# A change to a kernel

A Trainium2 kernel in Tile for eight cores. Each change is traced through the code before it is run; then its result is given, and at the end why.

## The inputs

From the reference program:

~~~python
D_MODEL = 2048
BATCH = 1
SEQ = 512
DEPTH = 1
HEAD_DIM = 128
N_HEADS = D_MODEL // HEAD_DIM
DIFF_HEADS = N_HEADS // 4
FOX_HEADS = (N_HEADS - DIFF_HEADS) // 2
SB_HEADS = N_HEADS - DIFF_HEADS - FOX_HEADS
DIFF_QK_DIM = HEAD_DIM // 2
FOX_W = FOX_HEADS * HEAD_DIM
SB_W = SB_HEADS * HEAD_DIM
DIFF_W = DIFF_HEADS * HEAD_DIM
DIFF_QK_W = DIFF_HEADS * 2 * DIFF_QK_DIM
MIX_W = FOX_W + SB_W + DIFF_W
SPLIT_SIZES = (FOX_W, FOX_W, FOX_W, FOX_W,
               SB_W, SB_W, SB_W, SB_W,
               DIFF_QK_W, DIFF_QK_W, DIFF_W, DIFF_W,
               FOX_HEADS)
VALUE_COLS = (False, False, True, False,
              False, False, True, False,
              False, False, True, False,
              False)
IN_W = sum(SPLIT_SIZES)
Q_BLOCK = 128
DEEPNORM_ALPHA = (2 * DEPTH) ** 0.25
DEEPNORM_BETA = (8 * DEPTH) ** -0.25
LN_EPS = 1e-5
SUBLN_EPS = 1e-5
NEG_INF = -1e30
kernel_name = "hybrid_fox_stickbreak_diffattn_deepnorm"
def setup_float32(seed: int = 0) -> dict:
    key = jax.random.key(0)
    ks = jax.random.split(key, 8)
    x = jax.random.normal(ks[0], (BATCH, SEQ, D_MODEL), jnp.float32)
    col_scale = jnp.concatenate([
        jnp.full((n,), DEEPNORM_BETA if is_v else 1.0, jnp.float32)
        for n, is_v in zip(SPLIT_SIZES, VALUE_COLS)])
    w_in = jax.random.normal(ks[1], (DEPTH, D_MODEL, IN_W), jnp.float32) * (D_MODEL ** -0.5) * col_scale
    b_f = jax.random.uniform(ks[2], (DEPTH, FOX_HEADS), jnp.float32, 1.0, 5.0)
    diff_lambda = 0.1 * jax.random.normal(ks[3], (DEPTH, 4, DIFF_QK_DIM), jnp.float32)
    diff_subln_g = 1.0 + 0.02 * jax.random.normal(ks[4], (DEPTH, HEAD_DIM), jnp.float32)
    w_out = jax.random.normal(ks[5], (DEPTH, MIX_W, D_MODEL), jnp.float32) * (MIX_W ** -0.5) * DEEPNORM_BETA
    ln_g = 1.0 + 0.02 * jax.random.normal(ks[6], (DEPTH, D_MODEL), jnp.float32)
    ln_b = 0.02 * jax.random.normal(ks[7], (DEPTH, D_MODEL), jnp.float32)
    return {"x": x, "w_in": w_in, "b_f": b_f, "diff_lambda": diff_lambda,
            "diff_subln_g": diff_subln_g, "w_out": w_out, "ln_g": ln_g, "ln_b": ln_b}
def setup_float32(seed=0):
    import zlib
    import numpy as np
    out = dict(_drawn_inputs(seed))
    spreads = {}
    factors = {'b_f': 26.68, 'diff_lambda': 8.0, 'diff_subln_g': 32.197, 'ln_g': 7.761, 'ln_b': 7.89}
    for name, (base, spread) in spreads.items():
        noise = np.random.default_rng([zlib.crc32(name.encode()), seed]).standard_normal(out[name].shape)
        drawn = base * np.exp(spread * noise) if base else spread * noise
        out[name] = __import__('jax').numpy.asarray(drawn.astype(out[name].dtype))
    for name, factor in factors.items():
        out[name] = (out[name] * factor).astype(out[name].dtype)
    return out
def setup_inputs():
    return {k: jnp.asarray(v).astype(jnp.bfloat16) for k, v in setup_float32(0).items()}
~~~

## The kernel

This version passes the check below.

~~~python
import math
import numpy as np
import concourse.bass as bass
from concourse import mybir
BF = mybir.dt.bfloat16
F32 = mybir.dt.float32
ALU = mybir.AluOpType
ACT = mybir.ActivationFunctionType
AX = mybir.AxisListType
GROUPS = [list(range(8))]
CORES = ("core_a", "core_b", "hbm")
BIG = 1e30
ALPHA = 2.0 ** 0.25
LAM_INIT = 0.8 - 0.6 * math.exp(0.0)
def input_shard_spec():
    return {
        "w_out": (None, None, CORES),
        "ln_g": (None, CORES),
        "ln_b": (None, CORES),
    }
def kernel(tc, ins, outs):
    nc = tc.nc
    out = outs[0]
    x = ins["x"][0]
    w_in = ins["w_in"][0]
    pid = nc.partition_id()
    kind_idx = (pid * 11) >> 5
    def within(v, hi):
        return nc.s_assert_within(v, 0, hi, skip_runtime_bounds_check_because="pid is in range(8)")
    slopes = nc.inline_tensor(
        np.array([[0, 0]] * 6 + [[2.0 ** -2, 2.0 ** -4], [2.0 ** -6, 2.0 ** -8]], dtype=np.float32), name="slopes")
    from contextlib import ExitStack
    with ExitStack() as es:
        cp = es.enter_context(tc.sbuf_pool(name="const", bufs=1))
        wk = es.enter_context(tc.sbuf_pool(name="work", bufs=3))
        pp = es.enter_context(tc.psum_pool(name="ps", bufs=8))
        def bank(dt=F32):
            return pp.tile([128, 512 if dt == F32 else 1024], dt, name="bank", tag="bank")
        wv = w_in.rearrange("(k p) c -> p k c", p=128)
        xv = x.rearrange("(a p) d -> p a d", p=128)
        xT = cp.tile([128, 16, 512], BF, name="xT")
        chunks = [(0, 2), (2, 4), (4, 8), (8, 12), (12, 16)]
        wg = cp.tile([128, 16, 258], BF, name="wg")
        wqk = cp.tile([128, 16, 2, 256], BF, name="wqk")
        wvv = cp.tile([128, 16, 256], BF, name="wvv")
        wo = cp.tile([128, 16, 256], BF, name="wo")
        xres = cp.tile([128, 4, 256], BF, name="xres")
        lng = cp.tile([128, 256], BF, name="lng")
        lnb = cp.tile([128, 256], BF, name="lnb")
        bfb = cp.tile([128, 2], BF, name="bfb")
        slp = cp.tile([128, 2], F32, name="slp")
        lpb = cp.tile([128, 4, 64], BF, name="lpb")
        sgb = cp.tile([128, 128], BF, name="sgb")
        base = pid * 256 + kind_idx * 2304
        step = 768 - (kind_idx >> 1) * 256
        cols = [within(base + step * s_ if s_ else base, 8192 - 256) for s_ in range(4)]
        p3 = pid & 3
        fcol = (p3 - ((p3 + 1) >> 2)) * 2
        def xload(k0, k1):
            nc.sync.dma_start_transpose(out=xT[:, k0:k1, :], in_=x[:, k0 * 128:k1 * 128])
        def wload(eng, k0, k1):
            ks = slice(k0, k1)
            for s_ in range(2):
                eng.dma_start(out=wqk[:, ks, s_, :], in_=wv[:, ks, bass.ds(cols[s_], 256)])
            eng.dma_start(out=wg[:, ks, 0:256], in_=wv[:, ks, bass.ds(cols[3], 256)])
        xload(0, 2)
        xload(2, 4)
        wload(nc.scalar, 0, 2)
        xload(4, 8)
        wload(nc.scalar, 2, 4)
        xload(8, 12)
        nc.scalar.dma_start(out=wg[:, :, 256:258], in_=wv[:, :, bass.ds(within(fcol + 8192, 8196), 2)])
        wload(nc.scalar, 4, 8)
        xload(12, 16)
        wload(nc.scalar, 8, 12)
        wload(nc.sync, 12, 16)
        nc.sync.dma_start(out=wvv[:], in_=wv[:, :, bass.ds(cols[2], 256)])
        nc.sync.dma_start(out=bfb[:], in_=ins["b_f"][0:1, bass.ds(within(fcol, 4), 2)].to_broadcast([128, 2]))
        nc.sync.dma_start(out=slp[:], in_=slopes[bass.ds(within(pid, 7), 1), :].to_broadcast([128, 2]))
        nc.sync.dma_start(out=lpb[:].rearrange("p a b -> p (a b)"), in_=ins["diff_lambda"].rearrange("o a b -> o (a b)").to_broadcast([128, 256]))
        nc.sync.dma_start(out=sgb[:], in_=ins["diff_subln_g"][0:1, :].to_broadcast([128, 128]))
        nc.sync.dma_start(out=wo[:], in_=ins["w_out"][0].rearrange("(k p) c -> p k c", p=128))
        nc.sync.dma_start(out=xres[:], in_=xv[:, :, bass.ds(within(pid * 256, 1792), 256)])
        nc.sync.dma_start(out=lng[:], in_=ins["ln_g"][0:1, :].to_broadcast([128, 256]))
        nc.sync.dma_start(out=lnb[:], in_=ins["ln_b"][0:1, :].to_broadcast([128, 256]))
        ident = cp.tile([128, 128], BF, name="ident")
        identf = cp.tile([128, 128], F32, name="identf")
        nc.gpsimd.memset(identf[:], 1.0)
        nc.gpsimd.affine_select(out=identf[:], in_=identf[:], compare_op=ALU.is_equal, fill=0.0, base=0, pattern=[[-1, 128]], channel_multiplier=1)
        nc.vector.tensor_copy(ident[:], identf[:])
        mqk = cp.tile([128, 128], BF, name="mqk")
        nc.gpsimd.memset(mqk[:], 0.0)
        nc.gpsimd.affine_select(out=mqk[:], in_=mqk[:], compare_op=ALU.is_ge, fill=BIG, base=0, pattern=[[-1, 128]], channel_multiplier=1)
        m01 = cp.tile([128, 128], BF, name="m01")
        nc.gpsimd.memset(m01[:], 1.0)
        nc.gpsimd.affine_select(out=m01[:], in_=m01[:], compare_op=ALU.is_gt, fill=0.0, base=0, pattern=[[1, 128]], channel_multiplier=-1)
        mkq = cp.tile([128, 128], BF, name="mkq")
        nc.gpsimd.memset(mkq[:], 0.0)
        nc.gpsimd.affine_select(out=mkq[:], in_=mkq[:], compare_op=ALU.is_gt, fill=-BIG, base=0, pattern=[[1, 128]], channel_multiplier=-1)
        ntri = cp.tile([128, 128], BF, name="ntri")
        nc.gpsimd.memset(ntri[:], -1.0)
        nc.gpsimd.affine_select(out=ntri[:], in_=ntri[:], compare_op=ALU.is_ge, fill=0.0, base=0, pattern=[[-1, 128]], channel_multiplier=1)
        nones = cp.tile([128, 128], BF, name="nones")
        nc.vector.memset(nones[:], -1.0)
        sel = cp.tile([2, 2, 128], F32, name="sel")
        nc.gpsimd.memset(sel[:], -1.0)
        nc.gpsimd.affine_select(out=sel[:], in_=sel[:], compare_op=ALU.is_equal, fill=0.0, base=0, pattern=[[-1, 2], [0, 128]], channel_multiplier=1)
        ones2 = cp.tile([2, 512], F32, name="ones2")
        nc.vector.memset(ones2[:], 1.0)
        zero = cp.tile([128, 512], BF, name="zero")
        nc.vector.memset(zero[:], 0.0)
        epsc = cp.tile([128, 1], F32, name="epsc")
        nc.vector.memset(epsc[:], 1e-5)
        mine = [cp.tile([128, 2, 128], BF, name=f"mine{j}") for j in range(4)]
        allo = [cp.tile([128, 8, 2, 128], BF, name=f"allo{j}") for j in range(4)]
        st = [cp.tile([128, 6], F32, name=f"st{j}") for j in range(4)]
        allst = [cp.tile([128, 8, 6], F32, name=f"allst{j}") for j in range(4)]
        fin = [cp.tile([128, 256], BF, name=f"fin{j}") for j in range(4)]
        allfin = [cp.tile([128, 8, 256], BF, name=f"allfin{j}") for j in range(4)]
        def arm(cc, kind):
            sems = cc.sems
            npd = 2 if kind == "diff" else 1
            qs = {"fox": -(128 ** -0.5), "sb": 128 ** -0.5, "diff": -(64 ** -0.5)}[kind]
            warm = bank()
            for _ in range(10):
                nc.tensor.matmul(warm[:], zero[:, 0:128], zero[:], start=True, stop=True)
            qk = {(s_, h): bank() for h in range(2) for s_ in range(2)}
            gps = {}
            ng = 258 if kind == "fox" else 256
            def gmm(a, k):
                nc.tensor.matmul(gps[a][:, 0:ng], xT[:, k, a * 128:(a + 1) * 128], wg[:, k, 0:ng], start=k == 0, stop=k == 15)
            for a in range(2):
                gps[a] = bank()
            for k in range(20):
                if k < 16:
                    for (s_, h), t in qk.items():
                        nc.tensor.matmul(t[:], wqk[:, k, s_, h * 128:(h + 1) * 128], xT[:, k, :], start=k == 0, stop=k == 15)
                if k >= 4:
                    for a in range(2):
                        gmm(a, k - 4)
            qT, kT = [], []
            for h in range(2):
                qT.append(wk.tile([128, 512], BF, name=f"qT{h}", bufs=1))
                kT.append(wk.tile([128, 512], BF, name=f"kT{h}", bufs=1))
                nc.scalar.mul(qT[h][:], qk[0, h][:], qs)
                nc.vector.tensor_copy(kT[h][:], qk[1, h][:])
            Bb = [wk.tile([128, 512], F32, name=f"B{h}", bufs=1) for h in range(2)]
            if kind == "fox":
                crow = wk.tile([2, 512], F32, name="crow", bufs=1)
            if kind == "diff":
                it = wk.tile([128, 512], F32, name="it", bufs=1)
                nc.gpsimd.iota(it[:], pattern=[[1, 512]], base=0, channel_multiplier=0, allow_small_or_imprecise_dtypes=True)
                for h in range(2):
                    nc.gpsimd.tensor_scalar(out=Bb[h][:], in0=it[:], scalar1=slp[:, h:h + 1], scalar2=-1.0, op0=ALU.mult, op1=ALU.mult)
                pr = wk.tile([128, 2, 64], F32, name="pr", bufs=1)
                lpv = lpb[:].rearrange("p (a b) d -> p a b d", b=2)
                nc.vector.tensor_mul(pr[:], lpv[:, :, 0, :], lpv[:, :, 1, :])
                ls = wk.tile([128, 2], F32, name="ls", bufs=1)
                nc.vector.tensor_reduce(out=ls[:], in_=pr[:], axis=AX.X, op=ALU.add)
                nc.scalar.activation(ls[:], ls[:], ACT.Exp)
                nlam = wk.tile([128, 1], F32, name="nlam", bufs=1)
                nc.vector.tensor_scalar(out=nlam[:], in0=ls[:, 0:1], scalar1=ls[:, 1:2], scalar2=-1.0, op0=ALU.subtract, op1=ALU.mult)
                nc.vector.tensor_scalar(out=nlam[:], in0=nlam[:], scalar1=-LAM_INIT, scalar2=None, op0=ALU.add)
                sg8 = wk.tile([128, 2, 128], F32, name="sg8", bufs=1)
                for h in range(2):
                    nc.vector.tensor_scalar(out=sg8[:, h, :], in0=sgb[:], scalar1=0.5 * (1.0 - LAM_INIT), scalar2=None, op0=ALU.mult)
            def forget(half):
                u = wk.tile([128, 2, 2], F32, name="u", bufs=2)
                for j in range(2):
                    nc.vector.scalar_tensor_tensor(out=u[:, j, :], in0=gps[2 * half + j][:, 256:258], scalar=-1.0, in1=bfb[:], op0=ALU.mult, op1=ALU.subtract)
                uf = u[:].rearrange("p a b -> p (a b)")
                au = wk.tile([128, 4], F32, name="au", bufs=2)
                nc.vector.tensor_scalar(out=au[:], in0=uf, scalar1=40.0, scalar2=None, op0=ALU.min)
                nc.scalar.activation(au[:], au[:], ACT.Exp)
                nc.scalar.activation(au[:], au[:], ACT.Ln, bias=1.0)
                sp = wk.tile([128, 4], F32, name="sp", bufs=2)
                nc.vector.tensor_max(sp[:], uf, au[:])
                rps = bank()
                for j in range(2):
                    nc.tensor.transpose(rps[0:2, j * 128:(j + 1) * 128], sp[:, 2 * j:2 * j + 2], identf[:])
                hs = slice(256 * half, 256 * half + 256)
                nc.vector.tensor_tensor_scan(out=crow[:, hs], data0=ones2[:, 0:256], data1=rps[0:2, 0:256], initial=crow[:, 255:256] if half else 0.0, op0=ALU.mult, op1=ALU.add)
                bps = bank()
                for h in range(2):
                    nc.tensor.matmul(bps[:, 256 * h:256 * h + 256], sel[:, h, :], crow[:, hs], start=True, stop=True, skip_group_check=True)
                    nc.scalar.copy(Bb[h][:, hs], bps[:, 256 * h:256 * h + 256])
            gs = wk.tile([128, 4, 256], F32, name="gs", bufs=1)
            def silu(a):
                th = wk.tile([128, 256], F32, name="th", bufs=2)
                nc.scalar.activation(th[:], gps[a][:, 0:256], ACT.Tanh, scale=0.5)
                nc.vector.scalar_tensor_tensor(out=gs[:, a, :], in0=th[:], scalar=1.0, in1=gps[a][:, 0:256], op0=ALU.add, op1=ALU.mult)
                if kind == "diff":
                    nc.gpsimd.tensor_mul(gs[:, a, :], gs[:, a, :], sg8[:].rearrange("p a b -> p (a b)"))
            vs = wk.tile([128, 4, 256], BF, name="vs", bufs=1)
            def vproj(a):
                ps = bank()
                for k in range(16):
                    nc.tensor.matmul(ps[:, 0:256], xT[:, k, a * 128:(a + 1) * 128], wvv[:, k, :], start=k == 0, stop=k == 15)
                nc.vector.tensor_copy(vs[:, a, :], ps[:, 0:256])
            def gproj(a):
                gps[a] = bank()
                for k in range(16):
                    gmm(a, k)
            U = {}
            def S(u):
                h, i = u % 2, u // 2
                n = 128 * (i + 1)
                qsl = slice(i * 128, (i + 1) * 128)
                if kind == "sb":
                    z = bank()
                    for kb in range(i + 1):
                        nc.tensor.matmul(z[:, kb * 128:(kb + 1) * 128], kT[h][:, kb * 128:(kb + 1) * 128], qT[h][:, qsl], start=True, stop=True, skip_group_check=True)
                    e = wk.tile([128, 512], F32, name="L", bufs=4)
                    nc.vector.tensor_scalar(out=e[:, 0:n], in0=z[:, 0:n], scalar1=40.0, scalar2=None, op0=ALU.min)
                    nc.scalar.activation(e[:, 0:n], e[:, 0:n], ACT.Exp)
                    nc.scalar.activation(e[:, 0:n], e[:, 0:n], ACT.Ln, bias=1.0)
                    U[u] = (z, e)
                    return
                Ps = []
                den = wk.tile([128, 2], F32, name="den", bufs=4)
                for c in range(npd):
                    dsl = slice(c * 64, (c + 1) * 64) if kind == "diff" else slice(0, 128)
                    s = bank()
                    nc.tensor.matmul(s[:, 0:n], qT[h][dsl, qsl], kT[h][dsl, 0:n], start=True, stop=False, skip_group_check=True)
                    nc.tensor.matmul(s[:, n - 128:n], ident[:], mqk[:], start=False, stop=True, skip_group_check=True)
                    L = wk.tile([128, 512], F32, name="L", bufs=4)
                    mn = wk.tile([128, 1], F32, name="mn", bufs=4)
                    nc.vector.tensor_tensor_reduce(L[:, 0:n], s[:, 0:n], Bb[h][:, 0:n], 1.0, 3.0e38, ALU.add, ALU.min, mn[:])
                    P = wk.tile([128, 512], BF, name="P", bufs=6)
                    nc.scalar.activation(P[:, 0:n], L[:, 0:n], ACT.Exp, bias=mn[:], scale=-1.0, accum_out=den[:, c:c + 1])
                    Ps.append(P)
                U[u] = (Ps, den)
            def M(u):
                h, i = u % 2, u // 2
                n = 128 * (i + 1)
                if kind == "sb":
                    z, e = U[u]
                    sp = wk.tile([128, 512], BF, name="spb", bufs=3)
                    nc.vector.tensor_max(sp[:, 0:n], z[:, 0:n], e[:, 0:n])
                    nc.vector.tensor_mul(sp[:, n - 128:n], sp[:, n - 128:n], m01[:])
                    U[u] = (z, sp)
                    return
                Ps, den = U[u]
                rd = wk.tile([128, 2], F32, name=f"rd{u}", bufs=1)
                nc.vector.reciprocal(rd[:, 0:npd], den[:, 0:npd])
                A = Ps[0]
                if kind == "diff":
                    r1 = wk.tile([128, 1], F32, name="r1", bufs=2)
                    nc.vector.scalar_tensor_tensor(out=r1[:], in0=rd[:, 1:2], scalar=nlam[:], in1=den[:, 0:1], op0=ALU.mult, op1=ALU.mult)
                    A = wk.tile([128, 512], BF, name="A", bufs=3)
                    nc.vector.scalar_tensor_tensor(out=A[:, 0:n], in0=Ps[1][:, 0:n], scalar=r1[:], in1=Ps[0][:, 0:n], op0=ALU.mult, op1=ALU.add)
                U[u] = (A, rd)
            def T(u):
                h, i = u % 2, u // 2
                n = 128 * (i + 1)
                pt = wk.tile([128, 512], BF, name="pt", bufs=5)
                if kind == "sb":
                    z, sp = U[u]
                    nc.tensor.matmul(z[:, n - 128:n], ident[:], mkq[:], start=False, stop=False, skip_group_check=True)
                    nc.tensor.matmul(z[:, 0:n], ntri[:], sp[:, 0:n], start=False, stop=i == 0, skip_group_check=True)
                    for k2 in range(1, i + 1):
                        for kb in range(k2):
                            nc.tensor.matmul(z[:, kb * 128:(kb + 1) * 128], nones[:], sp[:, k2 * 128:(k2 + 1) * 128], start=False, stop=k2 == i, skip_group_check=True)
                    nc.scalar.activation(pt[:, 0:n], z[:, 0:n], ACT.Exp)
                    U[u] = (pt, None)
                    return
                A, rd = U[u]
                tp = bank(BF)
                for kb in range(i + 1):
                    nc.tensor.transpose(tp[:, kb * 128:(kb + 1) * 128], A[:, kb * 128:(kb + 1) * 128], ident[:])
                nc.scalar.copy(pt[:, 0:n], tp[:, 0:n])
                U[u] = (pt, rd)
            OG = {}
            def PV(i):
                op = bank()
                og = wk.tile([128, 256], BF, name="og")
                for h in range(2):
                    pt, rd = U[2 * i + h]
                    for kb in range(i + 1):
                        nc.tensor.matmul(op[:, h * 128:(h + 1) * 128], pt[:, kb * 128:(kb + 1) * 128], vs[:, kb, h * 128:(h + 1) * 128], start=kb == 0, stop=kb == i, skip_group_check=True)
                if kind == "sb":
                    nc.vector.scalar_tensor_tensor(out=og[:], in0=op[:, 0:256], scalar=0.5, in1=gs[:, i, :], op0=ALU.mult, op1=ALU.mult)
                for h in range(2):
                    hs = slice(h * 128, (h + 1) * 128)
                    pt, rd = U[2 * i + h]
                    if kind == "fox":
                        rh = wk.tile([128, 1], F32, name="rh", bufs=4)
                        nc.vector.tensor_scalar(out=rh[:], in0=rd[:, 0:1], scalar1=0.5, scalar2=None, op0=ALU.mult)
                        nc.vector.scalar_tensor_tensor(out=og[:, hs], in0=op[:, hs], scalar=rh[:], in1=gs[:, i, hs], op0=ALU.mult, op1=ALU.mult)
                    elif kind == "diff":
                        sq = wk.tile([128, 128], F32, name="sq")
                        ss = wk.tile([128, 1], F32, name="ss", bufs=4)
                        nc.scalar.activation(sq[:], op[:, hs], ACT.Square, scale=rd[:, 0:1], accum_out=ss[:])
                        nc.scalar.activation(ss[:], ss[:], ACT.Ln, scale=1.0 / 128, bias=epsc[:])
                        nc.scalar.activation(ss[:], ss[:], ACT.Exp, scale=-0.5)
                        nc.vector.tensor_mul(ss[:], ss[:], rd[:, 0:1])
                        nc.vector.scalar_tensor_tensor(out=og[:, hs], in0=op[:, hs], scalar=ss[:], in1=gs[:, i, hs], op0=ALU.mult, op1=ALU.mult)
                OG[i] = og
            def O(i):
                og = OG[i]
                tp = bank(BF)
                for h in range(2):
                    nc.tensor.transpose(tp[:, h * 128:(h + 1) * 128], og[:, h * 128:(h + 1) * 128], ident[:])
                nc.vector.tensor_copy(mine[i][:].rearrange("p a b -> p (a b)"), tp[:, 0:256])
                inc = cc.remote_dma_broadcast_einops(allo[i][:].rearrange("p r a b -> p r (a b)"), mine[i][:].rearrange("p a b -> p (a b)"), remote_sem=sems[i], repeat="R p f -> S p R f")
                cc.wait_inc(sems[i], inc, acquire=[allo[i][:]])
            Y = {}
            def out1(i):
                y = bank()
                for c in range(8):
                    for h in range(2):
                        nc.tensor.matmul(y[:, 0:256], allo[i][:, c, h, :], wo[:, 2 * c + h, :], start=c + h == 0, stop=c + h == 8)
                t = wk.tile([128, 256], F32, name="t", bufs=4)
                nc.vector.scalar_tensor_tensor(out=t[:], in0=xres[:, i, :], scalar=ALPHA, in1=y[:, 0:256], op0=ALU.mult, op1=ALU.add)
                nc.vector.bn_stats(st[i][:], t[:])
                inc = cc.remote_dma_broadcast_einops(allst[i][:], st[i][:], remote_sem=sems[4 + i], repeat="R p f -> S p R f")
                cc.wait_inc(sems[4 + i], inc, acquire=[allst[i][:]])
                Y[i] = t
            def out2(i):
                t = Y[i]
                ag = wk.tile([128, 2], F32, name="ag", bufs=4)
                nc.vector.bn_aggr(ag[:], allst[i][:].rearrange("p a b -> p (a b)"))
                rs = wk.tile([128, 1], F32, name="rs", bufs=4)
                nc.scalar.activation(rs[:], ag[:, 1:2], ACT.Ln, bias=epsc[:])
                nc.scalar.activation(rs[:], rs[:], ACT.Exp, scale=-0.5)
                nc.vector.scalar_tensor_tensor(out=t[:], in0=t[:], scalar=ag[:, 0:1], in1=lng[:], op0=ALU.subtract, op1=ALU.mult)
                nc.vector.scalar_tensor_tensor(out=fin[i][:], in0=t[:], scalar=rs[:], in1=lnb[:], op0=ALU.mult, op1=ALU.add)
                inc = cc.remote_dma_broadcast_einops(allfin[i][:], fin[i][:], remote_sem=sems[8 + i], repeat="R p f -> S p R f")
                cc.wait_inc(sems[8 + i], inc, acquire=[allfin[i][:]])
                if kind == "fox":
                    nc.sync.dma_start(out=out[0, i * 128:(i + 1) * 128, :].rearrange("p (r f) -> p r f", r=8), in_=allfin[i][:])
            NLE = "natural_log_exp_and_others"
            if kind == "fox":
                nc.scalar.preload_act_table_set(NLE)
                forget(0)
            else:
                silu(0)
                silu(1)
            fills = {0: lambda: gproj(2), 1: lambda: gproj(3), 2: lambda: vproj(0), 3: lambda: vproj(1), 5: lambda: vproj(2), 6: lambda: out1(0), 7: lambda: vproj(3), 8: lambda: out1(1), 10: lambda: out1(2)}
            for t in range(11):
                if t < 8:
                    S(t)
                if t >= 4 and t % 2 == 0:
                    PV((t - 4) // 2)
                if t in fills:
                    fills[t]()
                if kind == "fox":
                    if t == 1:
                        forget(1)
                    if t == 2:
                        for a in range(4):
                            silu(a)
                        nc.scalar.preload_act_table_set(NLE)
                else:
                    if t == 0:
                        silu(2)
                    if t == 1:
                        silu(3)
                        nc.scalar.preload_act_table_set(NLE)
                if 1 <= t < 9:
                    M(t - 1)
                if 2 <= t < 10:
                    T(t - 2)
                if t >= 4 and t % 2 == 0:
                    O((t - 4) // 2)
                if t == 8:
                    out2(0)
                if t == 10:
                    out2(1)
            out2(2)
            out1(3)
            out2(3)
        shared = [t[:] for t in allo + allst + allfin]
        with tc.collective(replica_groups=GROUPS, shared_outs=shared, sems=12) as cc:
            for idx in tc.Switch(kind_idx, 3):
                with tc.manual_schedule(engines={mybir.EngineType.PE, mybir.EngineType.Activation, mybir.EngineType.DVE}):
                    arm(cc, ("fox", "sb", "diff")[idx])
~~~

## The check

Each version is built for the chip and then run in the instruction-level simulator with its race detector on. The run must end, and the outputs must be finite and agree with the reference within bounds. A version can fail by a data race, a semaphore race, a deadlock, NaN or inf, wrong values, a read of memory that it has not written, or a refusal by the build. The simulator fills memory that was never written with NaN and refuses most reads of bytes that still belong to an earlier tile. Tile gives a tile its slot at its first write; tiles of one tag take their slots in the order in which the code first writes them, while other ready work may be reordered; a deadlock over slots is found when the kernel is built. The race detector takes semaphore waits and drains, with what follows from them, as order. Queue order serves between TensorE's matmuls and transposes, except in the row-tile case below; on another engine it does not order a compute instruction's write after an earlier compute instruction's read, whatever the distance. It also counts as data races, when nothing orders them, two engines on one PSUM bank and 32-partition quadrant, reads included; two matmuls from different row tiles of one tiling mode into one bank and quadrant; and two Pool instructions in which different Q7 cores both read or both write the same 16 partitions, the cores being counted from each operand's start partition. A wait on an engine's compute instruction covers its earlier compute instructions. Most reads of SBUF or PSUM bytes last written under another tensor's name are refused, padding included.

## Change 1, to the kernel above

~~~diff
--- before.py
+++ after.py
@@ -122,31 +122,89 @@
             npd = 2 if kind == "diff" else 1
             qs = {"fox": -(128 ** -0.5), "sb": 128 ** -0.5, "diff": -(64 ** -0.5)}[kind]
             warm = bank()
-            for _ in range(10):
+            for _ in range(8):
                 nc.tensor.matmul(warm[:], zero[:, 0:128], zero[:], start=True, stop=True)
             qk = {(s_, h): bank() for h in range(2) for s_ in range(2)}
-            gps = {}
+            gps = [warm] + [bank() for _ in range(3)]
             ng = 258 if kind == "fox" else 256
             def gmm(a, k):
                 nc.tensor.matmul(gps[a][:, 0:ng], xT[:, k, a * 128:(a + 1) * 128], wg[:, k, 0:ng], start=k == 0, stop=k == 15)
-            for a in range(2):
-                gps[a] = bank()
-            for k in range(20):
-                if k < 16:
-                    for (s_, h), t in qk.items():
-                        nc.tensor.matmul(t[:], wqk[:, k, s_, h * 128:(h + 1) * 128], xT[:, k, :], start=k == 0, stop=k == 15)
-                if k >= 4:
-                    for a in range(2):
+            for k in range(16):
+                for (s_, h), t in qk.items():
+                    nc.tensor.matmul(t[:], wqk[:, k, s_, h * 128:(h + 1) * 128], xT[:, k, :], start=k == 0, stop=k == 15)
+                if 4 <= k:
+                    for a in range(4):
                         gmm(a, k - 4)
+            for a in range(4):
+                for k in range(12, 16):
+                    gmm(a, k)
             qT, kT = [], []
             for h in range(2):
                 qT.append(wk.tile([128, 512], BF, name=f"qT{h}", bufs=1))
                 kT.append(wk.tile([128, 512], BF, name=f"kT{h}", bufs=1))
                 nc.scalar.mul(qT[h][:], qk[0, h][:], qs)
                 nc.vector.tensor_copy(kT[h][:], qk[1, h][:])
-            Bb = [wk.tile([128, 512], F32, name=f"B{h}", bufs=1) for h in range(2)]
-            if kind == "fox":
-                crow = wk.tile([2, 512], F32, name="crow", bufs=1)
+            gsb = wk.tile([128, 4, 258], F32, name="gsb", bufs=1)
+            for a in range(4):
+                if a % 2 == 0:
+                    nc.scalar.copy(gsb[:, a, 0:ng], gps[a][:, 0:ng])
+                else:
+                    nc.vector.tensor_copy(gsb[:, a, 0:ng], gps[a][:, 0:ng])
+            gs = wk.tile([128, 4, 256], F32, name="gs", bufs=1)
+            gc = wk.tile([128, 4, 256], F32, name="gc", bufs=1)
+            for j in range(2):
+                js = slice(2 * j, 2 * j + 2)
+                nc.gpsimd.tensor_scalar(out=gc[:, js, :], in0=gsb[:, js, 0:256], scalar1=-40.0, scalar2=None, op0=ALU.max)
+            def silu(j):
+                js = slice(2 * j, 2 * j + 2)
+                nc.scalar.activation(gc[:, js, :], gc[:, js, :], ACT.Exp, scale=-1.0)
+                nc.scalar.activation(gc[:, js, :], gc[:, js, :], ACT.Ln, bias=1.0)
+                nc.scalar.activation(gc[:, js, :], gc[:, js, :], ACT.Exp, scale=-1.0)
+                nc.gpsimd.tensor_mul(gs[:, js, :], gc[:, js, :], gsb[:, js, 0:256])
+                if kind == "diff":
+                    nc.gpsimd.tensor_mul(gs[:, js, :], gs[:, js, :], sg4[:].rearrange("p (a c) d -> p a (c d)", a=2))
+            vs = wk.tile([128, 4, 256], BF, name="vs", bufs=1)
+            def vproj(a):
+                ps = bank()
+                for k in range(16):
+                    nc.tensor.matmul(ps[:, 0:256], xT[:, k, a * 128:(a + 1) * 128], wvv[:, k, :], start=k == 0, stop=k == 15)
+                    yield
+                nc.vector.tensor_copy(vs[:, a, :], ps[:, 0:256])
+            Y = {}
+            def out1(i):
+                y = bank()
+                for c in range(8):
+                    for h in range(2):
+                        nc.tensor.matmul(y[:, 0:256], allo[i][:, c, h, :], wo[:, 2 * c + h, :], start=c + h == 0, stop=c + h == 8)
+                        yield
+                t = wk.tile([128, 256], F32, name="t", bufs=4)
+                nc.vector.scalar_tensor_tensor(out=t[:], in0=xres[:, i, :], scalar=ALPHA, in1=y[:, 0:256], op0=ALU.mult, op1=ALU.add)
+                nc.vector.bn_stats(st[i][:], t[:])
+                inc = cc.remote_dma_broadcast_einops(allst[i][:], st[i][:], remote_sem=sems[4 + i], repeat="R p f -> S p R f")
+                cc.wait_inc(sems[4 + i], inc, acquire=[allst[i][:]])
+                Y[i] = t
+            fills = [vproj(a) for a in range(4)] + [out1(i) for i in range(4)]
+            def fill(n):
+                while n and fills:
+                    try:
+                        next(fills[0])
+                        n -= 1
+                    except StopIteration:
+                        fills.pop(0)
+            def out2(i):
+                t = Y[i]
+                ag = wk.tile([128, 2], F32, name="ag", bufs=4)
+                nc.vector.bn_aggr(ag[:], allst[i][:].rearrange("p a b -> p (a b)"))
+                rs = wk.tile([128, 1], F32, name="rs", bufs=4)
+                nc.scalar.activation(rs[:], ag[:, 1:2], ACT.Ln, bias=epsc[:])
+                nc.scalar.activation(rs[:], rs[:], ACT.Exp, scale=-0.5)
+                nc.vector.scalar_tensor_tensor(out=t[:], in0=t[:], scalar=ag[:, 0:1], in1=lng[:], op0=ALU.subtract, op1=ALU.mult)
+                nc.vector.scalar_tensor_tensor(out=fin[i][:], in0=t[:], scalar=rs[:], in1=lnb[:], op0=ALU.mult, op1=ALU.add)
+                inc = cc.remote_dma_broadcast_einops(allfin[i][:], fin[i][:], remote_sem=sems[8 + i], repeat="R p f -> S p R f")
+                cc.wait_inc(sems[8 + i], inc, acquire=[allfin[i][:]])
+                if kind == "fox":
+                    nc.sync.dma_start(out=out[0, i * 128:(i + 1) * 128, :].rearrange("p (r f) -> p r f", r=8), in_=allfin[i][:])
+            Bb = [wk.tile([128, 512], F32, name=f"B{h}", bufs=1) for h in range(2)] if kind != "sb" else None
             if kind == "diff":
                 it = wk.tile([128, 512], F32, name="it", bufs=1)
                 nc.gpsimd.iota(it[:], pattern=[[1, 512]], base=0, channel_multiplier=0, allow_small_or_imprecise_dtypes=True)
@@ -161,48 +219,11 @@
                 nlam = wk.tile([128, 1], F32, name="nlam", bufs=1)
                 nc.vector.tensor_scalar(out=nlam[:], in0=ls[:, 0:1], scalar1=ls[:, 1:2], scalar2=-1.0, op0=ALU.subtract, op1=ALU.mult)
                 nc.vector.tensor_scalar(out=nlam[:], in0=nlam[:], scalar1=-LAM_INIT, scalar2=None, op0=ALU.add)
-                sg8 = wk.tile([128, 2, 128], F32, name="sg8", bufs=1)
-                for h in range(2):
-                    nc.vector.tensor_scalar(out=sg8[:, h, :], in0=sgb[:], scalar1=0.5 * (1.0 - LAM_INIT), scalar2=None, op0=ALU.mult)
-            def forget(half):
-                u = wk.tile([128, 2, 2], F32, name="u", bufs=2)
-                for j in range(2):
-                    nc.vector.scalar_tensor_tensor(out=u[:, j, :], in0=gps[2 * half + j][:, 256:258], scalar=-1.0, in1=bfb[:], op0=ALU.mult, op1=ALU.subtract)
-                uf = u[:].rearrange("p a b -> p (a b)")
-                au = wk.tile([128, 4], F32, name="au", bufs=2)
-                nc.vector.tensor_scalar(out=au[:], in0=uf, scalar1=40.0, scalar2=None, op0=ALU.min)
-                nc.scalar.activation(au[:], au[:], ACT.Exp)
-                nc.scalar.activation(au[:], au[:], ACT.Ln, bias=1.0)
-                sp = wk.tile([128, 4], F32, name="sp", bufs=2)
-                nc.vector.tensor_max(sp[:], uf, au[:])
-                rps = bank()
-                for j in range(2):
-                    nc.tensor.transpose(rps[0:2, j * 128:(j + 1) * 128], sp[:, 2 * j:2 * j + 2], identf[:])
-                hs = slice(256 * half, 256 * half + 256)
-                nc.vector.tensor_tensor_scan(out=crow[:, hs], data0=ones2[:, 0:256], data1=rps[0:2, 0:256], initial=crow[:, 255:256] if half else 0.0, op0=ALU.mult, op1=ALU.add)
-                bps = bank()
-                for h in range(2):
-                    nc.tensor.matmul(bps[:, 256 * h:256 * h + 256], sel[:, h, :], crow[:, hs], start=True, stop=True, skip_group_check=True)
-                    nc.scalar.copy(Bb[h][:, hs], bps[:, 256 * h:256 * h + 256])
-            gs = wk.tile([128, 4, 256], F32, name="gs", bufs=1)
-            def silu(a):
-                th = wk.tile([128, 256], F32, name="th", bufs=2)
-                nc.scalar.activation(th[:], gps[a][:, 0:256], ACT.Tanh, scale=0.5)
-                nc.vector.scalar_tensor_tensor(out=gs[:, a, :], in0=th[:], scalar=1.0, in1=gps[a][:, 0:256], op0=ALU.add, op1=ALU.mult)
-                if kind == "diff":
-                    nc.gpsimd.tensor_mul(gs[:, a, :], gs[:, a, :], sg8[:].rearrange("p a b -> p (a b)"))
-            vs = wk.tile([128, 4, 256], BF, name="vs", bufs=1)
-            def vproj(a):
-                ps = bank()
-                for k in range(16):
-                    nc.tensor.matmul(ps[:, 0:256], xT[:, k, a * 128:(a + 1) * 128], wvv[:, k, :], start=k == 0, stop=k == 15)
-                nc.vector.tensor_copy(vs[:, a, :], ps[:, 0:256])
-            def gproj(a):
-                gps[a] = bank()
-                for k in range(16):
-                    gmm(a, k)
+                sg4 = wk.tile([128, 4, 128], F32, name="sg4", bufs=1)
+                for h in range(4):
+                    nc.gpsimd.tensor_scalar(out=sg4[:, h, :], in0=sgb[:], scalar1=1.0 - LAM_INIT, scalar2=None, op0=ALU.mult)
             U = {}
-            def S(u):
+            def Smm(u):
                 h, i = u % 2, u // 2
                 n = 128 * (i + 1)
                 qsl = slice(i * 128, (i + 1) * 128)
@@ -210,6 +231,20 @@
                     z = bank()
                     for kb in range(i + 1):
                         nc.tensor.matmul(z[:, kb * 128:(kb + 1) * 128], kT[h][:, kb * 128:(kb + 1) * 128], qT[h][:, qsl], start=True, stop=True, skip_group_check=True)
+                    U[u] = z
+                    return
+                U[u] = []
+                for c in range(npd):
+                    dsl = slice(c * 64, (c + 1) * 64) if kind == "diff" else slice(0, 128)
+                    s = bank()
+                    nc.tensor.matmul(s[:, 0:n], qT[h][dsl, qsl], kT[h][dsl, 0:n], start=True, stop=False, skip_group_check=True)
+                    nc.tensor.matmul(s[:, n - 128:n], ident[:], mqk[:], start=False, stop=True, skip_group_check=True)
+                    U[u].append(s)
+            def Ssoft(u):
+                h, i = u % 2, u // 2
+                n = 128 * (i + 1)
+                if kind == "sb":
+                    z = U[u]
                     e = wk.tile([128, 512], F32, name="L", bufs=4)
                     nc.vector.tensor_scalar(out=e[:, 0:n], in0=z[:, 0:n], scalar1=40.0, scalar2=None, op0=ALU.min)
                     nc.scalar.activation(e[:, 0:n], e[:, 0:n], ACT.Exp)
@@ -218,11 +253,7 @@
                     return
                 Ps = []
                 den = wk.tile([128, 2], F32, name="den", bufs=4)
-                for c in range(npd):
-                    dsl = slice(c * 64, (c + 1) * 64) if kind == "diff" else slice(0, 128)
-                    s = bank()
-                    nc.tensor.matmul(s[:, 0:n], qT[h][dsl, qsl], kT[h][dsl, 0:n], start=True, stop=False, skip_group_check=True)
-                    nc.tensor.matmul(s[:, n - 128:n], ident[:], mqk[:], start=False, stop=True, skip_group_check=True)
+                for c, s in enumerate(U[u]):
                     L = wk.tile([128, 512], F32, name="L", bufs=4)
                     mn = wk.tile([128, 1], F32, name="mn", bufs=4)
                     nc.vector.tensor_tensor_reduce(L[:, 0:n], s[:, 0:n], Bb[h][:, 0:n], 1.0, 3.0e38, ALU.add, ALU.min, mn[:])
@@ -279,14 +310,12 @@
                     for kb in range(i + 1):
                         nc.tensor.matmul(op[:, h * 128:(h + 1) * 128], pt[:, kb * 128:(kb + 1) * 128], vs[:, kb, h * 128:(h + 1) * 128], start=kb == 0, stop=kb == i, skip_group_check=True)
                 if kind == "sb":
-                    nc.vector.scalar_tensor_tensor(out=og[:], in0=op[:, 0:256], scalar=0.5, in1=gs[:, i, :], op0=ALU.mult, op1=ALU.mult)
+                    nc.vector.tensor_mul(og[:], op[:, 0:256], gs[:, i, :])
                 for h in range(2):
                     hs = slice(h * 128, (h + 1) * 128)
                     pt, rd = U[2 * i + h]
                     if kind == "fox":
-                        rh = wk.tile([128, 1], F32, name="rh", bufs=4)
-                        nc.vector.tensor_scalar(out=rh[:], in0=rd[:, 0:1], scalar1=0.5, scalar2=None, op0=ALU.mult)
-                        nc.vector.scalar_tensor_tensor(out=og[:, hs], in0=op[:, hs], scalar=rh[:], in1=gs[:, i, hs], op0=ALU.mult, op1=ALU.mult)
+                        nc.vector.scalar_tensor_tensor(out=og[:, hs], in0=op[:, hs], scalar=rd[:, 0:1], in1=gs[:, i, hs], op0=ALU.mult, op1=ALU.mult)
                     elif kind == "diff":
                         sq = wk.tile([128, 128], F32, name="sq")
                         ss = wk.tile([128, 1], F32, name="ss", bufs=4)
@@ -304,71 +333,69 @@
                 nc.vector.tensor_copy(mine[i][:].rearrange("p a b -> p (a b)"), tp[:, 0:256])
                 inc = cc.remote_dma_broadcast_einops(allo[i][:].rearrange("p r a b -> p r (a b)"), mine[i][:].rearrange("p a b -> p (a b)"), remote_sem=sems[i], repeat="R p f -> S p R f")
                 cc.wait_inc(sems[i], inc, acquire=[allo[i][:]])
-            Y = {}
-            def out1(i):
-                y = bank()
-                for c in range(8):
-                    for h in range(2):
-                        nc.tensor.matmul(y[:, 0:256], allo[i][:, c, h, :], wo[:, 2 * c + h, :], start=c + h == 0, stop=c + h == 8)
-                t = wk.tile([128, 256], F32, name="t", bufs=4)
-                nc.vector.scalar_tensor_tensor(out=t[:], in0=xres[:, i, :], scalar=ALPHA, in1=y[:, 0:256], op0=ALU.mult, op1=ALU.add)
-                nc.vector.bn_stats(st[i][:], t[:])
-                inc = cc.remote_dma_broadcast_einops(allst[i][:], st[i][:], remote_sem=sems[4 + i], repeat="R p f -> S p R f")
-                cc.wait_inc(sems[4 + i], inc, acquire=[allst[i][:]])
-                Y[i] = t
-            def out2(i):
-                t = Y[i]
-                ag = wk.tile([128, 2], F32, name="ag", bufs=4)
-                nc.vector.bn_aggr(ag[:], allst[i][:].rearrange("p a b -> p (a b)"))
-                rs = wk.tile([128, 1], F32, name="rs", bufs=4)
-                nc.scalar.activation(rs[:], ag[:, 1:2], ACT.Ln, bias=epsc[:])
-                nc.scalar.activation(rs[:], rs[:], ACT.Exp, scale=-0.5)
-                nc.vector.scalar_tensor_tensor(out=t[:], in0=t[:], scalar=ag[:, 0:1], in1=lng[:], op0=ALU.subtract, op1=ALU.mult)
-                nc.vector.scalar_tensor_tensor(out=fin[i][:], in0=t[:], scalar=rs[:], in1=lnb[:], op0=ALU.mult, op1=ALU.add)
-                inc = cc.remote_dma_broadcast_einops(allfin[i][:], fin[i][:], remote_sem=sems[8 + i], repeat="R p f -> S p R f")
-                cc.wait_inc(sems[8 + i], inc, acquire=[allfin[i][:]])
-                if kind == "fox":
-                    nc.sync.dma_start(out=out[0, i * 128:(i + 1) * 128, :].rearrange("p (r f) -> p r f", r=8), in_=allfin[i][:])
-            NLE = "natural_log_exp_and_others"
             if kind == "fox":
-                nc.scalar.preload_act_table_set(NLE)
-                forget(0)
+                Smm(0)
+                Smm(1)
+                uu = wk.tile([128, 4, 2], F32, name="uu", bufs=1)
+                for h in range(2):
+                    nc.vector.tensor_scalar(out=uu[:, :, h], in0=gsb[:, :, 256 + h], scalar1=-1.0, scalar2=bfb[:, h:h + 1], op0=ALU.mult, op1=ALU.subtract)
+                uf = uu[:].rearrange("p a b -> p (a b)")
+                au = wk.tile([128, 8], F32, name="au", bufs=1)
+                nc.vector.tensor_scalar(out=au[:], in0=uf, scalar1=40.0, scalar2=None, op0=ALU.min)
+                nc.scalar.activation(au[:], au[:], ACT.Exp)
+                nc.scalar.activation(au[:], au[:], ACT.Ln, bias=1.0)
+                spf = wk.tile([128, 8], F32, name="spf", bufs=1)
+                nc.vector.tensor_max(spf[:], uf, au[:])
+                fill(8)
+                rps = bank()
+                for j in range(4):
+                    nc.tensor.transpose(rps[0:2, j * 128:(j + 1) * 128], spf[:, 2 * j:2 * j + 2], identf[:])
+                crow = wk.tile([2, 512], F32, name="crow", bufs=1)
+                nc.vector.tensor_tensor_scan(out=crow[:], data0=ones2[:], data1=rps[0:2, :], initial=0.0, op0=ALU.mult, op1=ALU.add)
+                silu(0)
+                fill(10)
+                for h in range(2):
+                    bps = bank()
+                    nc.tensor.matmul(bps[:], sel[:, h, :], crow[:], start=True, stop=True)
+                    nc.scalar.copy(Bb[h][:], bps[:])
+                Ssoft(0)
+                Ssoft(1)
+                nf = [0, 0, 8, 8]
             else:
+                Smm(0)
+                Ssoft(0)
+                fill(8)
+                Smm(1)
+                Ssoft(1)
                 silu(0)
-                silu(1)
-            fills = {0: lambda: gproj(2), 1: lambda: gproj(3), 2: lambda: vproj(0), 3: lambda: vproj(1), 5: lambda: vproj(2), 6: lambda: out1(0), 7: lambda: vproj(3), 8: lambda: out1(1), 10: lambda: out1(2)}
-            for t in range(11):
-                if t < 8:
-                    S(t)
+                nf = [0, 8, 8, 8]
+            for t in range(1, 11):
+                if 2 <= t < 8:
+                    Smm(t)
+                    Ssoft(t)
                 if t >= 4 and t % 2 == 0:
                     PV((t - 4) // 2)
-                if t in fills:
-                    fills[t]()
-                if kind == "fox":
-                    if t == 1:
-                        forget(1)
-                    if t == 2:
-                        for a in range(4):
-                            silu(a)
-                        nc.scalar.preload_act_table_set(NLE)
+                if t < 4:
+                    fill(nf[t])
+                elif t < 8:
+                    fill(8)
                 else:
-                    if t == 0:
-                        silu(2)
-                    if t == 1:
-                        silu(3)
-                        nc.scalar.preload_act_table_set(NLE)
+                    fill(16)
+                if t == 2:
+                    silu(1)
                 if 1 <= t < 9:
                     M(t - 1)
                 if 2 <= t < 10:
                     T(t - 2)
                 if t >= 4 and t % 2 == 0:
                     O((t - 4) // 2)
-                if t == 8:
+                if t == 9:
                     out2(0)
                 if t == 10:
                     out2(1)
+            fill(15)
             out2(2)
-            out1(3)
+            fill(1000)
             out2(3)
         shared = [t[:] for t in allo + allst + allfin]
         with tc.collective(replica_groups=GROUPS, shared_outs=shared, sems=12) as cc:
~~~

### Trace

1. Hunks in order.
- Prologue: warm-up goes from 10 to 8 matmuls. `gps = [warm] + [bank() for _ in range(3)]`, so all four gate banks are held at once. The k loop is reshaped and the last four k of `gmm` become a tail.
- New SBUF tiles `gsb` [128,4,258] F32 and `gc` [128,4,256] F32. `silu(j)` now takes a pair of row blocks and uses Exp/Ln/Exp, with Pool multiplies.
- `vproj` and `out1` become generators. `fills` and `fill(n)` drive them. `out2` moves up with its body unchanged.
- Diff constants: `sg8` becomes `sg4` [128,4,128], written by Pool. `forget` and `gproj` go.
- `S` is split into `Smm` (PE, banks) and `Ssoft`. The factor 0.5 leaves `PV`.
- The driver has a fox forget block inlined (`uu`, `au`, `spf`, `rps`, `crow`, `bps`), the `nf` counts, a new t loop, and `fill(15)`, `fill(1000)` at the end. Both preloads of the table set go.

2. PSUM at the start. First writes are warm, four `qk` tiles, then gps[1..3]: 1+4+3 = 8 tiles for `bufs=8`. The ninth bank is first written in `Smm(0)`, which needs a released slot. `warm` is last read by `nc.scalar.copy(gsb[:, 0, 0:ng], gps[0]...)`, and the `qk` banks by `nc.scalar.mul(qT...)` and the `kT` copy. All of these precede `Smm(0)` in code and wait only on matmuls already issued. No cycle over slots appears here.

3. `warm` reused as gate bank 0: does the warm-up result leak into the gate? `gmm(0, 0)` runs at k=4 with `start=k == 0`, and a `first_mm` matmul overwrites what it covers. Columns 0:ng are overwritten, k 1..15 add, and only 0:ng is read. For k: the loop 4..15 issues `gmm(a, 0..11)` and the tail issues 12..15, so 16 per bank, each once. The groups sit in different banks, so no flag clears a neighbour's bits.

4. `gsb`: columns 0:ng are written for all four a. Fox has ng=258, so `gsb[:, :, 256 + h]` is written before `uu` reads it. For sb and diff, only 0:256 is written and only `0:256` is read. Pool reads `gsb`, in SBUF, which is legal; PSUM is read only by the Scalar and Vector copies.

5. `silu`: `gc` = max(g, -40), then exp(-gc) is at most e^40, finite in fp32; ln(1+e), then exp of its negative gives the sigmoid. `gs` = sigmoid times `gsb`. The old form was g(1+tanh(g/2)) = 2g·sigmoid, with 0.5 applied later in `PV` or in `sg8`. The new form drops the 0.5 in sb (`tensor_mul`), in fox (`scalar=rd[:, 0:1]`) and in `sg4`. The scaling agrees in all three arms. `sg4` viewed as `p (a c) d -> p a (c d)` is [128,2,256], matching `gs[:, js, :]`, and it is written before `silu(0)` is called in the diff arm.

6. Fox forget: `uu` = -f - b from `scalar1=-1.0`, `bfb[:, h:h + 1]`, the same as before. `spf[:, 2*j:2*j+2]` is [128,2] for row block j, transposed to `rps[0:2, j*128...]`, j 0..3, which fills 512 columns. The scan runs once over 512 with `initial=0.0`, equal to the two chained halves. `sel` times `crow` goes into one 512-column bank per h. `Bb` is written before `Ssoft(0)`. Closed.

7. Table sets: with the preloads gone, do Exp and Ln meet a wrong table? The Trainium skill states that a pass of the compiler back end puts a load before every activation that needs one, so this costs time only.

8. `fill` semantics. Each `yield` follows one matmul, and `n` falls by 1 per yield. The tail of a generator (copy, or bn_stats and broadcast) runs only at the next `next()`, which raises StopIteration and does not lower `n`. Steps 1–64 are vproj 0..3; 65–80 out1(0); 81–96 out1(1); 97–112 out1(2); 113–128 out1(3).

9. sb and diff count: 8 before the loop; t=1: 16, t=2: 24, t=3: 32, t=4: 40, t=5: 48, t=6: 56, t=7: 64, t=8: 80, t=9: 96, t=10: 112. `PV(0)` at t=4 needs the vs[0] copy, issued at step 17 (t=2). `PV(1)` at t=6 needs step 33 (t=4). `PV(2)` at t=8 needs step 49 (t=6). `PV(3)` at t=10 needs step 65 (t=8). `out2(0)` at t=9 needs Y[0], set at step 81 (t=9, earlier in the body). `out2(1)` at t=10 needs step 97 (t=10). The last trip ends exactly at 112, the last out1(2) matmul. `fill(15)` then runs its tail and 15 matmuls of out1(3), after `O(3)`. This arm is consistent.

10. Fox count: `fill(8)` and `fill(10)` give 18 before the loop, and `nf = [0, 0, 8, 8]`. t=1: 18, t=2: 26, t=3: 34, t=4: 42, t=5: 50, t=6: 58, t=7: 66, t=8: 82, t=9: 98, t=10: 114. The `PV` and `out2` needs are met no later than in step 9: vs copies at t=2 or before, t=3, t=5, t=7. Fox is two steps ahead of the other arms from t=1 on.

11. Do these two extra steps matter? Steps 65, 66 (out1(0)) fall at t=7 after `O(0)` at t=4. Steps 81, 82 (out1(1)) fall at t=8 after `O(1)` at t=6. Steps 97, 98 (out1(2)) fall at t=9 after `O(2)` at the end of t=8. Steps 113, 114 (out1(3)) fall in the t=10 `fill(16)`. In that trip the order is `PV(3)`, `fill(16)`, `M`/`T` (off), then `O((t - 4) // 2)` = `O(3)`. So fox issues `matmul(y[:, 0:256], allo[3][:, 0, h, :], ...)` for c=0, h=0 and 1 before `O(3)`.

12. Who writes `allo[3]` before that? Its only writer is `remote_dma_broadcast_einops(allo[i]...)` in `O(i)`, and the only acquire is `cc.wait_inc(sems[3], inc, acquire=[allo[3][:]])`, also in `O(3)`. No memset touches `allo`. Could the scheduler move the matmuls later? PE is in `manual_schedule`, so the code order stands on TensorE, and `O(3)`'s own transposes on PE come after them. Fox's slice c=0 therefore has no local write and no wait behind it. On fox cores 1 and 2, core 0 may also broadcast into it, unordered with this read, so a race is possible too. Other cores' `O(3)` comes at about the same point, after `PV(3)` plus a remote DMA, so the bytes are normally still unwritten.

13. Remaining places: `Smm(0)` and `Smm(1)` hold two score banks beside `rps`, `bps` and one open fill bank in fox, well below 8. In diff, two banks per u are freed by `Ssoft`. The open `y` or `ps` bank uses its own 2 KiB bank, so interleaved groups do not share flags. SBUF growth is `gsb`+`gc` near 8 KiB with `th` gone, so the sum is skipped.

14. Weighing. On the fox cores every schedule places two out1(3) matmuls ahead of the broadcast and wait that fill `allo[3]`. The certain fault is the read of memory not yet written; NaN in `y` and the race with remote writes come from the same lines and rank behind it. The forecast is failure by an unwritten read.

Verdict before the run: it reads memory that it has not written, or goes out of bounds (chance of passing: 4 in 100).

### Result

The version read memory that it had not written, or went out of bounds.

~~~text
concourse.bass_interp.WorkerFailure: Worker process crashed during simulation: 1 (exit code 1), 2 (exit code 1), 3 (exit code 1)
Worker 1 raised RuntimeError: Attempt to read data for sbuf tensor allo3_191 (id: 36) accessed memory that's uninitialized
(The other workers' errors are in this exception's `raised`, and on stderr.)
~~~

## Trying a fix

Steps 10 to 12 found it: worker 1 runs the fox arm and reads `allo3_191`, the `allo[3]` of matmuls 113 and 114, before `O(3)`. A repair must end t=10 at 112; `nf` holds the surplus two and keeps the earlier fills.

~~~diff
--- before.py
+++ after.py
@@ -361,5 +361,5 @@
                 Ssoft(0)
                 Ssoft(1)
-                nf = [0, 0, 8, 8]
+                nf = [0, 0, 8, 6]
             else:
                 Smm(0)
~~~

Fox now counts 18, 26, 32, 40, 48, 56, 64, 80, 96, 112, so `out1(3)` begins in `fill(15)`, behind `O(3)` and its wait. The copies of `vs` still fall at t=2, 4, 6 and 8, before the `PV` that needs each, and `Y[0]` and `Y[1]` are set before `out2`. Two later bank releases match the other arms. What remains is a race or wrong value in the rewritten gate that the crash hid; that risk looks small. Chance of passing: 88 in 100.

The patched version passed the check.

The run confirms that ending fox at 112 suffices; the patched version was not run on a chip. It cures the fault and gives up two filler matmuls at t=3. "must end t=10 at 112" is false: calling `O(3)` before that trip's fill would also serve. "still fall" is false for three `vs` copies, earlier at t=3, 5 and 7; "t=2" is false for the first copy, which follows step 16 inside `fill(10)`, before the loop, in both versions. "Two later bank releases" is false: three `ps` and four `y` releases move later, the last `y` from `fill(15)` to `fill(1000)`.

## Why change 1 failed

Here `cc.wait_inc` by itself executes nothing: it makes this core's later reads and writes of the acquired buffer wait for the count. Before the change, `out1(3)` was called after the loop, hence after the declaration. A chip would be harmed: the Trainium skill's architecture page says engines synchronize only through semaphores, so the matmul could take stale bytes into row block 3 (not run).

The trace in hindsight. The forecast was right, and steps 10 to 12 decided it.

Step 1 is false in "Both preloads of the table set go": three calls are removed, two in the fox arm and one in the other arms' branch.

Step 12's "PE is in `manual_schedule`, so the code order stands" is read off a name that the printed text does not explain; the message bears it out for this read. The race with remote writes that step 12 raised was not reported in any run. It has the same cause, and the patched version lacks it, because `out1(3)` now follows `O(3)`'s declaration.

To carry over. When straight-line work becomes a generator advanced by counted fills, total the count separately for every arm, and check that no step reading a collective's buffer comes before the call that sends it and declares its wait.
